# A change to a kernel

A Trainium2 kernel in Tile. Each change is traced through the code before it is run; then its result is given, and at the end why.

## The inputs

From the reference program:

~~~python
D_MODEL = 1024
BATCH = 1
SEQ = 1024
DEPTH = 1
NSA_HEADS = 8
NSA_KV_HEADS = 2
NSA_HEAD_DIM = 64
NSA_GROUP = NSA_HEADS // NSA_KV_HEADS
NSA_WIDTH = NSA_HEADS * NSA_HEAD_DIM
NSA_KV_WIDTH = NSA_KV_HEADS * NSA_HEAD_DIM
CMP_BLOCK = 32
CMP_STRIDE = 16
CMP_HIDDEN = 256
SEL_BLOCK = 64
N_SELECT = 8
WINDOW = 512
QUERY_BLOCK = 64
GDN_HEADS = 4
GDN_HEAD_DIM = 128
GDN_WIDTH = GDN_HEADS * GDN_HEAD_DIM
GDN_CONV = 4
GDN_CHUNK = 64
MIX_WIDTH = NSA_WIDTH + GDN_WIDTH
D_FF = 2816
FFN_CONV = 3
EPS = 1e-6
SPLIT_SIZES = (NSA_WIDTH, 6 * NSA_KV_WIDTH, 3 * NSA_HEADS, 3 * GDN_WIDTH, GDN_WIDTH, GDN_HEADS, GDN_HEADS)
IN_WIDTH = sum(SPLIT_SIZES)
SPLIT_POINTS = tuple(int(v) for v in np.cumsum(SPLIT_SIZES)[:-1])
kernel_name = "hymba_nsa_gdn_convffn"
_drawn_inputs = setup_inputs
def setup_inputs(seed: int = 0) -> dict:
    key = jax.random.key(seed)
    ks = jax.random.split(key, 24)
    L = DEPTH
    f32 = jnp.float32
    nrm = lambda k, shape, scale: jax.random.normal(k, shape, f32) * scale
    dt = jnp.exp(jax.random.uniform(ks[13], (L, GDN_HEADS), f32, np.log(1e-3), np.log(1e-1)))
    return {
        "x": nrm(ks[0], (BATCH, SEQ, D_MODEL), 1.0),
        "norm_mix": 1.0 + nrm(ks[1], (L, D_MODEL), 0.02),
        "w_in": nrm(ks[2], (L, D_MODEL, IN_WIDTH), D_MODEL ** -0.5),
        "cmp_pos_k": nrm(ks[3], (L, CMP_BLOCK, NSA_HEAD_DIM), 0.1),
        "cmp_pos_v": nrm(ks[4], (L, CMP_BLOCK, NSA_HEAD_DIM), 0.1),
        "cmp_k_w1": nrm(ks[5], (L, CMP_BLOCK * NSA_HEAD_DIM, CMP_HIDDEN), (CMP_BLOCK * NSA_HEAD_DIM) ** -0.5),
        "cmp_k_b1": nrm(ks[6], (L, CMP_HIDDEN), 0.01),
        "cmp_k_w2": nrm(ks[7], (L, CMP_HIDDEN, NSA_HEAD_DIM), CMP_HIDDEN ** -0.5),
        "cmp_v_w1": nrm(ks[8], (L, CMP_BLOCK * NSA_HEAD_DIM, CMP_HIDDEN), (CMP_BLOCK * NSA_HEAD_DIM) ** -0.5),
        "cmp_v_b1": nrm(ks[9], (L, CMP_HIDDEN), 0.01),
        "cmp_v_w2": nrm(ks[10], (L, CMP_HIDDEN, NSA_HEAD_DIM), CMP_HIDDEN ** -0.5),
        "nsa_norm": 1.0 + nrm(ks[11], (L, NSA_WIDTH), 0.02),
        "gdn_conv": nrm(ks[12], (L, GDN_CONV, 3 * GDN_WIDTH), GDN_CONV ** -0.5),
        "gdn_a_log": jnp.log(jax.random.uniform(ks[14], (L, GDN_HEADS), f32, 1.0, 16.0)),
        "gdn_dt_bias": dt + jnp.log(-jnp.expm1(-dt)),
        "gdn_norm": 1.0 + nrm(ks[15], (L, GDN_HEAD_DIM), 0.02),
        "w_out": nrm(ks[16], (L, MIX_WIDTH, D_MODEL), MIX_WIDTH ** -0.5),
        "norm_ffn": 1.0 + nrm(ks[17], (L, D_MODEL), 0.02),
        "ffn_up": nrm(ks[18], (L, D_MODEL, 2 * D_FF), D_MODEL ** -0.5),
        "ffn_conv": nrm(ks[19], (L, FFN_CONV, 2 * D_FF), FFN_CONV ** -0.5),
        "ffn_down": nrm(ks[20], (L, D_FF, D_MODEL), D_FF ** -0.5),
        "norm_final": 1.0 + nrm(ks[21], (D_MODEL,), 0.02),
    }
def setup_inputs(seed=0):
    import zlib
    import numpy as np
    out = dict(_drawn_inputs(seed))
    spreads = {}
    factors = {'cmp_pos_k': 2.844,
     'cmp_k_b1': 8.0,
     'cmp_v_b1': 5.808,
     'nsa_norm': 4.494,
     'gdn_norm': 8.0,
     'norm_ffn': 4.633,
     'norm_final': 2.748}
    for name, (base, spread) in spreads.items():
        noise = np.random.default_rng([zlib.crc32(name.encode()), seed]).standard_normal(out[name].shape)
        drawn = base * np.exp(spread * noise) if base else spread * noise
        out[name] = jnp.asarray(drawn.astype(out[name].dtype))
    for name, factor in factors.items():
        out[name] = (out[name] * factor).astype(out[name].dtype)
    return out
~~~

## The kernel

This version passes the check below. Parts that the changes do not touch are left out, as marked.

~~~python
from contextlib import ExitStack
import numpy as np
import concourse.bass as bass
import concourse.tile as tile
from concourse import mybir
from concourse._compat import with_exitstack
F32 = mybir.dt.float32
F32R = mybir.dt.float32r
AF = mybir.ActivationFunctionType
ALU = mybir.AluOpType
AX = mybir.AxisListType
PSUM = bass.MemoryType.PSUM
DRAM = bass.MemoryType.DRAM
P = 128
SEQ = 1024
NT = SEQ // P
DM = 1024
NK = DM // P
D_FF = 2816
NFF = D_FF // P
EPS = 1e-6
NEG = -1.0e30
V_NMIX, V_NNSA, V_NGDN, V_NFFN = 0, 8, 12, 13
V_GCONV = 21
V_FCONV = V_GCONV + 12 * 4
V_B1 = V_FCONV + 44 * 3
V_POS = V_B1 + 4
V_END = V_POS + 32
C_ID, C_U, C_CO, C_C0, C_C1, C_GM, C_ZI = 0, 128, 256, 384, 512, 640, 704
C_WM = 960
C_CM = C_WM + 640
C_RV = C_CM + NT * 64
C_SK = C_RV + 1
C_SA = C_SK + 4 * 16
C_TL = C_SA + 4 * 16
C_END = C_TL + 256
# ... lines 37 to 69 left out
def interleave(gens, part=None):
    live = [[0, n, g] for g, n in gens]
    while live:
        e = min(live, key=lambda e: (e[0] + 0.5) / e[1])
        e[0] += 1
        if next(e[2], live) is live or (e[2] is part and e[0] >= e[1]):
            live.remove(e)
def bc(ap, axis, n):
    ap = ap.unsqueeze(axis)
    shape = list(ap.shape)
    shape[axis] = n
    return ap.broadcast_to(shape)
def split_weight(K, src, n=1024, low=None, pool=None, tags=("wh", "wl"), bufs=None):
    nc = K.nc
    raw = K.wp.tile([P, n], F32, name="w_raw", tag="raw", bufs=K.wbufs[0])
    nc.sync.dma_start(raw, src)
    pool, bufs = pool or K.wp, bufs or K.wbufs[1]
    wh = pool.tile([P, n], F32R, name="w_h", tag=tags[0], bufs=bufs)
    nc.scalar.activation(wh, raw, AF.Copy)
    wl = pool.tile([P, n], F32R, name="w_l", tag=tags[1], bufs=bufs)
    (low or nc.gpsimd).tensor_tensor(out=wl, in0=raw, in1=wh.bitcast(F32), op=ALU.subtract)
    return wh, wl
def mm3(nc, out, terms):
    n = len(terms)
    for i, (ah, al, bh, bl) in enumerate(terms):
        nc.tensor.matmul(out, ah, bh, start=(i == 0), stop=False)
        nc.tensor.matmul(out, ah, bl, start=False, stop=False)
        nc.tensor.matmul(out, al, bh, start=False, stop=(i == n - 1))
def rsqrt_col(K, out, in_, n, scale, bias):
    nc = K.nc
    nc.vector.tensor_scalar(out=out, in0=in_, scalar1=scale, scalar2=bias, op0=ALU.mult, op1=ALU.add)
    nc.gpsimd.tensor_tensor(out=out, in0=out, in1=K.mhalf[:, 0:n], op=ALU.pow)
def norm_transpose(K, b, get_tile, gain_col, pool, psum, tag, banks):
    nc = K.nc
    dst = slice(b * 512, (b + 1) * 512)
    xs = []
    ps = {}
    def transpose(k, j):
        if k not in ps:
            ps[k] = psum.tile([P, 512], F32, name="nt_ps", tag=tag)
        nc.tensor.transpose(ps[k][:, j * P:(j + 1) * P], xs[j][:, k * P:(k + 1) * P], K.ident)
    for j in range(4):
        xt = get_tile(4 * b + j)
        xn = pool.tile([P, DM], F32, name="nt_xn", tag="nt_xn", bufs=5)
        ss = pool.tile([P, 1], F32, name="nt_ss", tag="nt_ss", bufs=4)
        nc.scalar.activation(xn, xt, AF.Square, accum_out=ss)
        rs = pool.tile([P, 1], F32, name="nt_rs", tag="nt_rs", bufs=4)
        rsqrt_col(K, rs, ss, 1, 1.0 / DM, EPS)
        nc.vector.tensor_scalar(out=xn, in0=xt, scalar1=rs, scalar2=None, op0=ALU.mult)
        xs.append(xn)
        for k in range(min(NK, banks)):
            transpose(k, j)
    for k in range(NK):
        if k not in ps:
            for j in range(4):
                transpose(k, j)
        g = K.vec[:, gain_col + k:gain_col + k + 1]
        nc.scalar.activation(K.hH[:, k, dst], ps[k], AF.Copy, scale=g)
        nc.vector.scalar_tensor_tensor(out=K.hL[:, k, dst], in0=ps[k], scalar=g, in1=K.hH[:, k, dst].bitcast(F32),
                                       op0=ALU.mult, op1=ALU.subtract)
def proj_block(K, w, b):
    wh, wl = w
    ps = K.pp.tile([P, 512], F32, name="proj_ps", tag="proj")
    d = slice(b * 512, (b + 1) * 512)
    mm3(K.nc, ps, [(wh[:, k * P:(k + 1) * P], wl[:, k * P:(k + 1) * P], K.hH[:, k, d], K.hL[:, k, d])
                   for k in range(NK)])
    return ps
def gdn_gates(K, b):
# ... lines 138 to 140 left out
    t = lambda n, shape=(P, 4, 4): tp.tile(list(shape), F32, name=n, tag=n)
# ... lines 142 to 159 left out
    for kk in range(8, 0, -1):
# ... lines 161 to 170 left out
    ps = K.pg.tile([P, 4, 16], F32, name="g_ps", tag="ga", bufs=K.gab)
# ... lines 172 to 176 left out
    pt = K.pg.tile([16, P], F32, name="g_pt", tag="ga", bufs=K.gab)
# ... lines 178 to 181 left out
def gdn_pre(K, t):
    nc = K.nc
    st = Ctx()
    tok = slice(t * P, (t + 1) * P)
    kq = K.gl.tile([P, 2, 4, P], F32, name="kq", tag="kq", bufs=3)
    nc.sync.dma_start(kq, K.d_kqv[:, 0:2, :, tok])
    hs = slice(t * 4, (t + 1) * 4)
    sm = K.gs.tile([P, 8, 4], F32, name="sm", tag="sm", bufs=6)
    sq = K.gt.tile([P, 8, P], F32, name="sq", tag="junk")
    nc.scalar.activation(sq, kq.rearrange("p w h t -> p (w h) t"), AF.Square)
    ug = K.gt.tile([P, 4, 64], F32, name="ug", tag="ug")
    nc.gpsimd.tensor_tensor(out=ug, in0=bc(K.gmask, 1, 4), in1=bc(K.g[:, hs], 2, 64), op=ALU.mult)
    nd = K.pg.tile([P, 264], F32, name="nd_ps", tag="ga", bufs=K.gab)
# ... lines 195 to 198 left out
    dt = K.gt.tile([P, 4, 64], F32, name="dt", tag="dt", bufs=2)
# ... lines 200 to 205 left out
    kk = K.pg.tile([P, 4, 2, 64], F32, name="kk_ps", tag="ga", bufs=K.gab)
# ... lines 207 to 210 left out
    B = K.gp.tile([P, 4, 64], F32, name="B", tag="B")
# ... lines 212 to 216 left out
    at = K.gp.tile([P, 4, 64], F32, name="at", tag="at")
    nc.vector.tensor_tensor(out=at, in0=kk[:, :, 1, :], in1=dt, op=ALU.mult)
    nc.gpsimd.tensor_tensor(out=at, in0=at, in1=bc(K.gmask, 1, 4), op=ALU.mult)
    st.kq, st.at, st.B, st.sm = kq, at, B, sm
    return st
def gdn_scale(K, t, st):
    nc = K.nc
    tok = slice(t * P, (t + 1) * P)
    hs = slice(t * 4, (t + 1) * 4)
    sm = st.sm
    vT = K.gl.tile([P, 4, P], F32, name="vT", tag="vT", bufs=1)
    nc.sync.dma_start(vT, K.d_kqv[:, 2, :, tok])
    gb = K.gl.tile([P, 4, P], F32, name="gb", tag="gb", bufs=1)
    nc.sync.dma_start(gb, bc(K.d_eg[t * 4:(t + 1) * 4, :], 0, P))
    def tr(src):
        ps = K.pg.tile([P, 4, P], F32, name="tr_ps", tag="ga", bufs=K.gab)
        for h in range(4):
            nc.tensor.transpose(ps[:, h, :], src[:, h, :], K.ident)
        return ps
# ... lines 236 to 238 left out
    kp = tr(st.kq[:, 0])
    keg = K.gp.tile([P, 4, P], F32, name="keg", tag="keg", bufs=3)
    nc.vector.tensor_tensor(out=keg, in0=kp, in1=bc(K.eg[:, hs], 2, P), op=ALU.mult)
    kt = K.gp.tile([P, 4, P], F32, name="kt", tag="kt")
    nc.vector.tensor_tensor(out=kt, in0=kp, in1=bc(sm[:, 4, :], 2, P), op=ALU.mult)
    vp = tr(vT)
    vv = K.gp.tile([P, 4, P], F32, name="vv", tag="vv")
    nc.vector.tensor_tensor(out=vv, in0=vp, in1=bc(sm[:, 3, :], 2, P), op=ALU.mult)
    wq = K.gp.tile([P, 4, 2 * P], F32, name="wq", tag="wq")
    nc.gpsimd.tensor_tensor(out=wq[:, :, 64:192], in0=st.kq[:, 1], in1=gb, op=ALU.mult)
    st.kt, st.wq, st.keg, st.vv = kt, wq, keg, vv
def gdn_blocks(K, p):
    nc = K.nc
    db, dz = K.d_blk[p % 2], K.d_z[p % 2]
    bb = K.gt.tile([P, 32, 32], F32, name="bb", tag="bb")
    nc.sync.dma_start(bb, bc(db.rearrange("t b h j i -> (t b h) j i"), 1, 4))
    z = K.gt.tile([P, 8, 32], F32, name="zb", tag="zb")
    nc.vector.tensor_copy(z, K.zinit)
    for j in range(31):
        na, n = min(8, j + 1), 31 - j
        tmp = K.gt.tile([P, 8, 32], F32, name="ztmp", tag="ztmp", bufs=2)
# ... lines 260 to 264 left out
def gdn_solve(K, t, st):
# ... lines 266 to 274 left out
    qps = K.pg.tile([P, 4, 32], F32, name="q_ps", tag="gb", bufs=K.gbb)
# ... lines 276 to 281 left out
    xps = K.pg.tile([P, 4, 32], F32, name="x_ps", tag="gb", bufs=K.gbb)
# ... lines 283 to 289 left out
    ups = K.pg.tile([P, 4, P], F32, name="u_ps", tag="gb", bufs=K.gbb)
    for h in range(4):
        nc.tensor.matmul(ups[:, h, :], Z[:, h, :], vv[:, h, :], start=True, stop=True)
    wps = K.pg.tile([P, 4, P], F32, name="w_ps", tag="gb", bufs=K.gbb)
# ... lines 294 to 298 left out
    st.u = vv
def gdn_scan(K, t, st):
    nc = K.nc
    o = st.u
    o2 = K.ps.tile([P, 4, P], F32, name="o_ps", tag="so")
    for c in range(2):
        r = slice(64 * c, 64 * c + 64)
        ro = slice(64 - 64 * c, 128 - 64 * c)
        m = K.ps.tile([P, 4, P], F32, name="m_ps", tag="sm")
        for h in range(4):
            nc.tensor.matmul(m[:, h, :], st.wq[:, h, c * P:(c + 1) * P], K.S[:, h, :], start=True, stop=True)
        vn = K.gt.tile([P, 4, P], F32, name="vn", tag="vn")
        nc.vector.tensor_tensor(out=vn[r], in0=st.u[r], in1=m[r], op=ALU.subtract)
        nc.scalar.activation(o[r], m[ro], AF.Copy)
        S = K.gt.tile([P, 4, P], F32, name="S", tag="S", bufs=2)
        nc.gpsimd.tensor_tensor(out=S, in0=K.S, in1=bc(K.egl[:, c, t * 4:(t + 1) * 4], 2, P), op=ALU.mult)
        s2 = K.ps.tile([P, 4, P], F32, name="s_ps", tag="ss")
# ... lines 316 to 320 left out
        K.S = S
    nc.vector.tensor_tensor(out=o, in0=o, in1=o2, op=ALU.add)
    st.o = o
def gdn_out(K, t, st):
    nc = K.nc
    sm, o = st.sm, st.o
    junk = K.gt.tile([P, 8, P], F32, name="junk3", tag="junk")
# ... lines 328 to 334 left out
    ps = K.pg.tile([P, 4, P], F32, name="ot_ps", tag="gb", bufs=K.gbb)
    for h in range(4):
        nc.tensor.transpose(ps[:, h, :], o[:, h, :], K.ident)
    tok = slice(t * P, (t + 1) * P)
    mx = K.gl.tile([P, 4, P], F32, name="zT", tag="zT", bufs=1)
# ... lines 340 to 342 left out
def conv_block(K, ct, b):
    nc = K.nc
    which, h = ct // 4, ct % 4
    ps = proj_block(K, split_weight(K, K.A["w_gdn"][ct]), b)
    raw = K.scr.tile([P, 3 + 512], F32, name="cv_raw", tag="cv_raw")
# ... lines 348 to 355 left out
    acc = K.scr.tile([P, 512], F32, name="cv_acc", tag="cv_acc")
    nc.scalar.activation(acc, ps, AF.Copy, scale=tap(3))
# ... lines 358 to 360 left out
    th = K.scr.tile([P, 512], F32, name="cv_th", tag="cv_th")
# ... lines 362 to 364 left out
def value_block(K, b, ws, pool, psum):
    nc = K.nc
    for i in range(4 * b, 4 * b + 4):
        ps = psum.tile([P, 288], F32, name="vg_ps", tag="vg")
        tok = slice(i * P, (i + 1) * P)
# ... lines 370 to 375 left out
        vs = pool.tile([P, 256], F32, name="vs", tag="vs")
        nc.scalar.activation(vs, ps[:, 0:256], AF.Copy)
        nc.sync.dma_start(K.d_v[:, i, :], vs)
        nc.vector.tensor_copy(K.G[:, i, :], ps[:, 256:288])
def value_weights(K, pool):
    return [split_weight(K, K.A["w_vg"][:, j * 864:j * 864 + n * 288], n * 288, pool=pool, tags=("vh", "vl"), bufs=3)
            for j, n in enumerate((3, 3, 2))]
def z_tile(K, h):
    nc = K.nc
    w = split_weight(K, K.A["w_z"][h])
    for b in range(2):
        ps = proj_block(K, w, b)
        th = K.scr.tile([P, 512], F32, name="z_th", tag="cv_th")
        nc.scalar.activation(th, ps, AF.Tanh, scale=0.5)
        nc.vector.scalar_tensor_tensor(out=th, in0=th, scalar=1.0, in1=ps, op0=ALU.add, op1=ALU.mult)
        nc.sync.dma_start(K.d_z_act[:, h, b * 512:(b + 1) * 512], th)
def phase_in(K, ctx):
    nc, tc, A = K.nc, K.tc, K.A
    K.pp = ctx.enter_context(tc.tile_pool(name="pp", bufs=2, space=PSUM))
    hp = ctx.enter_context(tc.tile_pool(name="hT", bufs=1, side="right"))
    K.hH = hp.tile([P, NK, SEQ], F32R, name="hH")
    K.hL = hp.tile([P, NK, SEQ], F32R, name="hL")
    with tc.block(schedule_with_timeline_sim=True):
        with ExitStack() as st:
            px = st.enter_context(tc.tile_pool(name="px", bufs=4, space=PSUM))
            pv = st.enter_context(tc.tile_pool(name="pv", bufs=2, space=PSUM))
            xp = st.enter_context(tc.tile_pool(name="xp", bufs=1, side="right"))
            def get_x(i):
                xt = xp.tile([P, DM], F32, name="xt", tag="xt", bufs=4)
                nc.sync.dma_start(xt, A["x"][i * P:(i + 1) * P, :])
                return xt
            xs = [get_x(i) for i in range(4)]
            load_constants(K)
            ws = value_weights(K, st.enter_context(tc.tile_pool(name="vw", bufs=3, side="right")))
            vsp = st.enter_context(tc.tile_pool(name="vs", bufs=2, side="right"))
# ... lines 411 to 414 left out
        K.scr = scr.enter_context(tc.tile_pool(name="scr", bufs=2, side="right"))
        with ExitStack() as st:
            K.pg = st.enter_context(tc.tile_pool(name="pg", bufs=2, space=PSUM))
            K.ps = st.enter_context(tc.tile_pool(name="psc", bufs=1, space=PSUM))
            mk = lambda n, b: st.enter_context(tc.tile_pool(name=n, bufs=b, side="right"))
            K.gl, K.gp, K.gs, K.gt, gx = mk("gl", 2), mk("gp", K.gpb), mk("gsm", 1), mk("gt", 1), mk("gx", 1)
            K.Zx = []
            for i in range(2):
                K.Zx.append(gx.tile([P, 4, P], F32, name=f"Zx{i}"))
            K.zt = gx.tile([P, 4, 32], F32, name="zt")
            K.qs = gx.tile([P, 4, 32], F32, name="qs")
            for tl in K.Zx + [K.qs]:
                nc.gpsimd.memset(tl, 0.0)
            K.tail = gx.tile([P, 12, 3], F32, name="tail")
            S = K.gt.tile([P, 4, P], F32, name="S", tag="S", bufs=2)
# ... lines 430 to 463 left out
        mk = lambda n, b, **kw: K.lctx.enter_context(tc.tile_pool(name=n, bufs=b, **kw))
        kp, vp, K.aq = mk("ks", 1), mk("vst", 1), mk("aq", 2)
        K.kst = [[kp.tile([P, SEQ], F32R, name=f"kst{w}{g}") for g in range(2)] for w in range(2)]
        K.vst = vp.tile([P, NT, 2, 2, P], F32R, name="vst")
        K.cat = vp.tile([P, C_END - C_WM], F32, name="cat")
        nc.sync.dma_start(K.cat, A["consts"][:, C_WM:])
        vr = scr.enter_context(tc.tile_pool(name="vraw", bufs=4, side="right"))
        for j in range(4):
            raw = vr.tile([P, 2, 2, 2, 64], F32, name="v_raw", tag="v_raw")
# ... lines 473 to 479 left out
        K.q0 = [query_parts(K, i) for i in range(2)]
        K.wo = out_weights(K, 0)
def evac_q(K, c):
    w = split_weight(K, K.A["w_q"][c])
    for b in range(2):
        ps = proj_block(K, w, b)
        q = K.scr.tile([P, 512], F32, name="q_s", tag="cv_th")
        K.nc.scalar.activation(q, ps, AF.Copy, scale=0.125)
        K.nc.sync.dma_start(K.d_q[:, c, b * 512:(b + 1) * 512], q)
def evac_k(K, which):
    nc = K.nc
    w = split_weight(K, K.A["w_ks"][which])
    for b in range(2):
        ps = proj_block(K, w, b)
        for g in range(2):
            ks = K.kst[which][g][:, b * 512:(b + 1) * 512]
            src = ps[64 * g:64 * g + 64, :]
            nc.scalar.activation(ks[0:64], src, AF.Copy)
            nc.vector.tensor_tensor(out=ks[64:128], in0=src, in1=ks[0:64].bitcast(F32), op=ALU.subtract)
def compress(K, which, pool):
    nc, A = K.nc, K.A
    w = split_weight(K, A["w_kc"][which])
    T = pool.tile([P, 8, 130], F32, name="cmp_T", tag="cmp_T", bufs=1)
    for b in range(2):
        ps = proj_block(K, w, b)
        for h in range(2):
            v = ps[64 * h:64 * h + 64, :].rearrange("p (n m r) -> p r m n", m=8, r=2)
            for r in range(2):
                o = T[64 * r:64 * r + 64, :, 64 * h + 32 * b:64 * h + 32 * b + 32]
                if r == 0:
                    nc.scalar.activation(o, v[:, r], AF.Copy)
                else:
                    nc.vector.tensor_copy(o, v[:, r])
    pos = K.vec[:, V_POS + 16 * which:V_POS + 16 * which + 16]
    nc.gpsimd.tensor_copy(T[:, :, 128:130], pos.rearrange("p (m r) -> p m r", r=2))
    x = pool.tile([P, 2, P], F32, name="cmp_x", tag="cmp_x", bufs=1)
    bias = pool.tile([P, 2], F32, name="cmp_b", tag="cmp_b", bufs=1)
    th = pool.tile([P, 2, P], F32, name="cmp_t", tag="cmp_t", bufs=1)
    for j in range(2):
        hp = K.pp.tile([P, 129], F32, name="cmp_ps", tag="proj")
        for o in range(2):
            w1 = K.wp.tile([P, 8, P], F32, name="w1_raw", tag="raw", bufs=K.wbufs[0])
            nc.sync.dma_start(w1, A["w1"][which, j, :, o])
            for m in range(8):
                nc.tensor.matmul(hp, w1[:, m, :], T[:, m, o:o + 129], start=(o + m == 0), stop=(o + m == 8))
        xj, tj = x[:, j, :], th[:, j, :]
        b1 = K.vec[:, V_B1 + 2 * which + j:V_B1 + 2 * which + j + 1]
# ... lines 527 to 533 left out
    w2 = pool.tile([P, 2, 64], F32, name="w2", tag="w2", bufs=1)
    nc.sync.dma_start(w2, A["w2"][which])
    if which == 0:
        kp = K.pp.tile([64, P], F32, name="kc_ps", tag="proj")
        for j in range(2):
            nc.tensor.matmul(kp, w2[:, j, :], x[:, j, :], start=(j == 0), stop=(j == 1))
        for h in range(2):
            src = kp[:, 64 * h:64 * h + 64]
            nc.scalar.activation(K.kc[0:64, h], src, AF.Copy, scale=0.5)
            nc.vector.scalar_tensor_tensor(out=K.kc[64:128, h], in0=src, scalar=0.5, in1=K.kc[0:64, h].bitcast(F32),
                                           op0=ALU.mult, op1=ALU.subtract)
    else:
        for h in range(2):
            vp = K.pp.tile([64, 64], F32, name="vc_ps", tag="proj")
            for j in range(2):
                nc.tensor.matmul(vp, x[:, j, 64 * h:64 * h + 64], w2[:, j, :], start=(j == 0), stop=(j == 1))
            nc.scalar.activation(K.vc[:, h, 0:64], vp, AF.Copy, scale=0.5)
            nc.vector.scalar_tensor_tensor(out=K.vc[:, h, 64:128], in0=vp, scalar=0.5,
                                           in1=K.vc[:, h, 0:64].bitcast(F32), op0=ALU.mult, op1=ALU.subtract)
def query_parts(K, i):
    nc = K.nc
    tok = slice(i * P, (i + 1) * P)
    qT = K.aq.tile([P, 4, P], F32, name="qT", tag="qT")
    nc.sync.dma_start(qT, K.d_q[:, :, tok])
    qH = K.aq.tile([P, 2, 4, P], F32R, name="qH", tag="qH")
    qL = K.aq.tile([P, 2, 4, P], F32R, name="qL", tag="qL")
    for par in range(2):
        src = qT[64 * par:64 * par + 64]
        for half in (par, 1 - par):
            d = slice(64 * half, 64 * half + 64)
            nc.scalar.activation(qH[d, par], src, AF.Copy)
        own = qH[64 * par:64 * par + 64, par].bitcast(F32)
        for half in range(2):
            d = slice(64 * half, 64 * half + 64)
            nc.gpsimd.tensor_tensor(out=qL[d, par], in0=src, in1=own, op=ALU.subtract)
    return qH, qL
def scores(K, i, g, q, U):
    nc = K.nc
    qH = lambda h: q[0][:, h % 2, 2 * g + h // 2, :]
    qL = lambda h: q[1][:, h % 2, 2 * g + h // 2, :]
    sums = K.asm.tile([P, 3, 4], F32, name="sums", tag="sums")
    nmax = K.asm.tile([P, 3, 4], F32, name="nmax", tag="nmax")
    fac = K.asm.tile([P, 3, 4], F32, name="fac", tag="fac")
    gates = K.sig[:, i, 12 * g:12 * g + 12].rearrange("p (h c) -> p c h", c=3)
    yield
    sc = K.p_s.tile([P, 4, 64], F32, name="sc_ps", tag="s")
    for h in range(4):
        nc.tensor.matmul(sc[:, h, :], qH(h), K.kc[:, g, :], start=True, stop=False)
        nc.tensor.matmul(sc[:, h, :], qL(h), K.kc[:, g, :], start=False, stop=True)
    pc = K.ap.tile([P, 4, 64], F32, name="pc", tag="pc", bufs=2)
    cmask = K.cat[:, C_CM - C_WM + i * 64:C_CM - C_WM + (i + 1) * 64]
# ... lines 585 to 594 left out
    if i >= 4:
        imp = K.asm.tile([P, 65], F32, name="imp", tag="imp")
        nc.gpsimd.memset(imp[:, 0:1], 0.0)
        nc.vector.tensor_reduce(out=imp[:, 1:65], in_=pc.rearrange("p h n -> p n h"), axis=AX.X, op=ALU.add)
        s = K.asm.tile([P, 16], F32, name="score", tag="score")
        nc.vector.tensor_reduce(out=s, in_=imp[:, 0:64].rearrange("p (j m) -> p j m", m=4), axis=AX.X, op=ALU.add)
        nc.vector.tensor_tensor(out=s, in0=s, in1=imp[:, 4:65:4], op=ALU.add)
        cs = slice((i - 4) * 16, (i - 3) * 16)
        nc.vector.tensor_tensor(out=s, in0=s, in1=K.cat[:, C_SK - C_WM:C_SA - C_WM][:, cs], op=ALU.mult)
        nc.vector.tensor_tensor(out=s, in0=s, in1=K.cat[:, C_SA - C_WM:C_TL - C_WM][:, cs], op=ALU.add)
        gt = K.asm.tile([P, 16, 16], F32, name="gt", tag="gt", bufs=1)
        eq = K.asm.tile([P, 16, 16], F32, name="eq", tag="eq", bufs=1)
# ... lines 607 to 612 left out
        bm = K.asm.tile([P, 16], F32, name="bm", tag="bm")
        nc.vector.tensor_reduce(out=bm, in_=gt, axis=AX.X, op=ALU.add)
        nc.vector.tensor_scalar(out=bm, in0=bm, scalar1=7.5, scalar2=NEG, op0=ALU.is_gt, op1=ALU.mult)
    (nc.vector if i < 4 else nc.gpsimd).tensor_tensor(out=pc, in0=pc, in1=bc(gates[:, 0, :], 2, 64), op=ALU.mult)
    yield
    wm = K.cat[:, 0:640]
    def branch(which, lo, hi, h, parts):
        n = hi - lo
        nm_ = "p_sel" if which else "p_win"
        p = K.ap.tile([P, 1024 if which else 640], F32, name=nm_, tag=nm_, bufs=K.abufs[which])[:, 0:n]
# ... lines 623 to 626 left out
        step = (n // P + nch - 1) // nch * P if not which else 512
        while c0 < hi:
            c1 = min(hi, c0 + step)
            ps = K.p_s.tile([P, c1 - c0], F32, name="s_ps", tag="s")
            ks = K.kst[0 if which else 1][g]
            nc.tensor.matmul(ps, qH(h), ks[:, c0:c1], start=True, stop=False)
            nc.tensor.matmul(ps, qL(h), ks[:, c0:c1], start=False, stop=True)
            for (a, b, m) in parts:
                a, b = max(a, c0), min(b, c1)
                if a >= b:
                    continue
                o, ii, mm = p[:, a - lo:b - lo], ps[:, a - c0:b - c0], m(a, b)
                if len(mm.shape) == 3:
                    o = o.rearrange("p (j k) -> p j k", k=64)
                    ii = ii.rearrange("p (j k) -> p j k", k=64)
                nc.vector.tensor_tensor_reduce(out=o, in0=ii, in1=mm, op0=ALU.add, op1=ALU.min, scale=-1.0,
                                               scalar=(-NEG if first else nm), accum_out=nm)
                first = False
            c0 = c1
        nc.scalar.activation(p, p, AF.Exp, scale=-1.0, bias=nm, accum_out=sums[:, 2 - which, h:h + 1])
        return p
    hi = (i + 1) * P
    lo = max(0, i - 4) * P
    off = 640 - (hi - lo)
    pw, pn = [], []
    for h in range(4):
        pw.append(branch(0, lo, hi, h, [(lo, hi, lambda a, b: wm[:, off + a - lo:off + b - lo])]))
        yield
    if i < 4:
        parts = [(0, hi, lambda a, b: wm[:, 640 - hi + a:640 - hi + b])]
    else:
        parts = [(0, i * P, lambda a, b: bc(bm[:, a // 64:b // 64], 2, 64)),
                 (i * P, hi, lambda a, b: wm[:, 512:640])]
    nc.vector.reciprocal(fac[:, 2, :], sums[:, 2, :])
    nc.vector.tensor_tensor(out=fac[:, 2, :], in0=fac[:, 2, :], in1=gates[:, 2, :], op=ALU.mult)
    for h in range(4):
        K.scale_eng[0][h](pw[h], fac[:, 2, h:h + 1])
    for h in range(4):
        pn.append(branch(1, 0, hi, h, parts))
        yield
    nc.vector.reciprocal(fac[:, 1, :], sums[:, 1, :])
    nc.vector.tensor_tensor(out=fac[:, 1, :], in0=fac[:, 1, :], in1=gates[:, 1, :], op=ALU.mult)
# ... lines 669 to 671 left out
def values(K, i, g, U):
    nc = K.nc
    pc, pw, pn, lo = U.pc, U.pw, U.pn, U.lo
    po = K.p_o.tile([P, 4, P], F32, name="po", tag="po")
    jobs = [([pc[:, h, :] for h in range(4)], K.vc[:, g, :], 64)]
    for k in range(lo // P, i + 1):
        jobs.append(([pw[h][:, k * P - lo:(k + 1) * P - lo] for h in range(4)], K.vst[:, k, 1, g, :], P))
    for k in range(i + 1):
        jobs.append(([pn[h][:, k * P:(k + 1) * P] for h in range(4)], K.vst[:, k, 0, g, :], P))
    for n, (src, v, kk) in enumerate(jobs):
        pt = K.p_t.tile([P, 4, P], F32, name="pt", tag="pt")
        for h in range(4):
            nc.tensor.transpose(pt[0:kk, h, :], src[h], K.ident)
        ph = K.ap.tile([P, 4, P], F32R, name="ph", tag="ph", bufs=3)
        pl = K.ap.tile([P, 4, P], F32R, name="pl", tag="pl", bufs=3)
        nc.scalar.activation(ph[0:kk], pt[0:kk], AF.Copy)
        nc.vector.tensor_tensor(out=pl[0:kk], in0=pt[0:kk], in1=ph[0:kk].bitcast(F32), op=ALU.subtract)
        nc.tensor.matmul(po, v, ph[0:kk], start=(n == 0), stop=False)
        nc.tensor.matmul(po, v, pl[0:kk], start=False, stop=(n == len(jobs) - 1))
        yield
    hh = K.ap.tile([64, 2, 4, P], F32, name="po_s", tag="po_s", bufs=1)
    for j in range(2):
        nc.scalar.activation(hh[:, j], po[64 * j:64 * j + 64], AF.Copy)
    e2 = nc.vector if i < 4 else nc.gpsimd
    for par in range(2):
        e2.tensor_tensor(out=U.oT[64 * par:64 * par + 64, 2 * g:2 * g + 2, :], in0=hh[:, 0, par::2, :],
                                in1=hh[:, 1, par::2, :], op=ALU.add)
def nsa_norm(K, i, o):
    nc = K.nc
    e2 = nc.vector if i < 4 else nc.gpsimd
    sq = K.an.tile([P, 4, P], F32, name="sq", tag="sq")
    nc.scalar.activation(sq, o, AF.Square)
    e2.tensor_tensor(out=sq[:, 0:2], in0=sq[:, 0:2], in1=sq[:, 2:4], op=ALU.add)
    e2.tensor_tensor(out=sq[:, 0], in0=sq[:, 0], in1=sq[:, 1], op=ALU.add)
    yield
    ps = K.p_s.tile([P, 1], F32, name="nrm_ps", tag="s")
    nc.tensor.matmul(ps, sq[:, 0], K.ones[:, 0:1], start=True, stop=True)
    r1 = K.an.tile([P, 1], F32, name="r1", tag="r1")
    rsqrt_col(K, r1, ps, 1, 1.0 / 512.0, EPS)
    dg = K.an.tile([P, P], F32, name="dg", tag="dg")
    e2.tensor_scalar(out=dg, in0=K.ident, scalar1=r1, scalar2=1.0, op0=ALU.mult, op1=ALU.mult)
    yield
    rp = K.p_s.tile([P, P], F32, name="rs_ps", tag="s")
    nc.tensor.matmul(rp, K.ones, dg, start=True, stop=True)
    rs = K.an.tile([P, P], F32, name="rs", tag="rs")
    nc.scalar.activation(rs, rp, AF.Copy)
    tok = slice(i * P, (i + 1) * P)
    e2.tensor_tensor(out=o, in0=o, in1=bc(rs, 1, 4), op=ALU.mult)
    for c in range(4):
        g = K.vec[:, V_NNSA + c:V_NNSA + c + 1]
        e2.tensor_scalar(out=K.mix[:, c, tok], in0=o[:, c], scalar1=g, scalar2=1.0, op0=ALU.mult, op1=ALU.mult)
def out_weights(K, n):
    return [split_weight(K, K.A["w_out"][n, kp]) for kp in (2, 3)]
def out_gdn(K, pool, psum):
    nc = K.nc
    for n in range(2):
        ws = out_weights(K, n) if n else K.wo
        for i in range(NT):
            raw = pool.tile([P, 4, P], F32, name="mraw", tag="mraw", bufs=1)
            nc.sync.dma_start(raw, K.d_mix[i])
            mh = pool.tile([P, 2, 4, P], F32R, name="mg", tag="mg", bufs=1)
            nc.scalar.activation(mh[:, 0], raw, AF.Copy)
            nc.gpsimd.tensor_tensor(out=mh[:, 1], in0=raw, in1=mh[:, 0].bitcast(F32), op=ALU.subtract)
            ps = psum.tile([P, 512], F32, name="og_ps", tag="og")
            mm3(nc, ps, [(mh[:, 0, k], mh[:, 1, k], ws[k // 2][0][:, (k % 2) * 512:(k % 2) * 512 + 512],
                          ws[k // 2][1][:, (k % 2) * 512:(k % 2) * 512 + 512]) for k in range(4)])
            y = pool.tile([P, 512], F32, name="og", tag="og", bufs=1)
            nc.scalar.activation(y, ps, AF.Copy)
            nc.sync.dma_start(K.d_x1[i, :, n * 512:n * 512 + 512], y)
            yield
def phase_attend(K, ctx):
    nc, tc = K.nc, K.tc
    mk = lambda n, b, **kw: ctx.enter_context(tc.tile_pool(name=n, bufs=b, **kw))
    K.asm, K.ap, K.an = mk("asm", 2, side="right"), mk("ap", 1, side="right"), mk("an", 1, side="right")
    K.abufs = (8, 8)
    def on_pool(p, f):
        nc.gpsimd.tensor_scalar(out=p, in0=p, scalar1=f, scalar2=1.0, op0=ALU.mult, op1=ALU.mult)
    def on_act(p, f):
        nc.scalar.activation(p, p, AF.Copy, scale=f)
    def on_dve(p, f):
        nc.vector.tensor_scalar(out=p, in0=p, scalar1=f, scalar2=None, op0=ALU.mult)
    K.scale_eng = ((on_pool, on_pool, on_pool, on_pool), (on_pool, on_pool, on_pool, on_pool))
    K.p_s = mk("p_s", 3, space=PSUM)
    K.p_t = mk("p_t", 3, space=PSUM)
    K.p_o = mk("p_o", 1, space=PSUM)
    og = out_gdn(K, mk("og", 1, side="right"), mk("p_g", 1, space=PSUM))
    old, q, qn, oT, norm = None, *K.q0, None, None
    for n in range(2 * NT + 1):
        new = None
        todo = []
        if n < 2 * NT:
            i, g = n // 2, n % 2
            new = Ctx()
            new.i, new.g = i, g
            if g == 0:
                if i:
                    q = qn
                if 0 < i < NT - 1:
                    qn = query_parts(K, i + 1)
                oT = K.an.tile([P, 4, P], F32, name="oT", tag="oT", bufs=2)
            new.oT = oT
            todo.append((scores(K, i, g, q, new), 11))
        if old is not None:
            todo.append((values(K, old.i, old.g, old), 1 + min(5, old.i + 1) + old.i + 1))
        if norm is not None:
            todo.append((norm, 3))
            norm = None
        todo.append((og, 1 if n < 2 * NT else 20))
        interleave(todo, og)
        if old is not None and old.g == 1:
            norm = nsa_norm(K, old.i, old.oT)
        old = new
    interleave([(norm, 3)])
def phase_out(K):
    nc, tc, A = K.nc, K.tc, K.A
    with ExitStack() as st:
        xp = st.enter_context(tc.tile_pool(name="xo", bufs=2, side="right"))
        po = st.enter_context(tc.tile_pool(name="po4", bufs=4, space=PSUM))
        px = st.enter_context(tc.tile_pool(name="pn2", bufs=4, space=PSUM))
        ws = [[split_weight(K, A["w_out"][0, kp]) for kp in range(2)],
              [split_weight(K, A["w_out"][1, kp], pool=xp, tags=("oh", "ol"), bufs=2) for kp in range(2)]]
        for i in range(NT):
            tok = slice(i * P, (i + 1) * P)
            mh = xp.tile([P, 4, P], F32R, name="mh", tag="mh")
            ml = xp.tile([P, 4, P], F32R, name="ml", tag="ml")
            nc.scalar.activation(mh, K.mix[:, :, tok], AF.Copy)
            nc.vector.tensor_tensor(out=ml, in0=K.mix[:, :, tok], in1=mh.bitcast(F32), op=ALU.subtract)
            xr = xp.tile([P, 2, DM], F32, name="x_res", tag="x_res")
            nc.sync.dma_start(xr[:, 0], A["x"][tok, :])
            nc.sync.dma_start(xr[:, 1], K.d_x1[i])
            nc.gpsimd.tensor_tensor(out=xr[:, 0], in0=xr[:, 0], in1=xr[:, 1], op=ALU.add)
            for n in range(2):
                cs = slice(n * 512, n * 512 + 512)
                ps = po.tile([P, 512], F32, name="out_ps", tag="out")
                mm3(nc, ps, [(mh[:, k], ml[:, k], ws[n][k // 2][0][:, (k % 2) * 512:(k % 2) * 512 + 512],
                              ws[n][k // 2][1][:, (k % 2) * 512:(k % 2) * 512 + 512]) for k in range(4)])
                nc.vector.tensor_tensor(out=K.x1[:, i, cs], in0=ps, in1=xr[:, 0, cs], op=ALU.add)
            if i % 4 == 3:
                norm_transpose(K, i // 4, lambda j: K.x1[:, j, :], V_NFFN, xp, px, "px", 4)
def phase_ffn(K, ctx, out):
    nc, tc, A = K.nc, K.tc, K.A
    cv = ctx.enter_context(tc.tile_pool(name="fconv", bufs=1, side="right"))
    K.pp = ctx.enter_context(tc.tile_pool(name="fpp", bufs=2, space=PSUM))
    pd = ctx.enter_context(tc.tile_pool(name="fpd", bufs=4, space=PSUM))
    def conv_tile(ct):
        wh, wl = split_weight(K, A["w_up"][ct], low=nc.gpsimd)
        ps = K.pp.tile([P, SEQ], F32, name="proj_ps", tag="proj")
        for b in range(2):
            d = slice(b * 512, (b + 1) * 512)
            mm3(nc, ps[:, d], [(wh[:, k * P:(k + 1) * P], wl[:, k * P:(k + 1) * P], K.hH[:, k, d], K.hL[:, k, d])
                               for k in range(NK)])
        raw = cv.tile([P, 2 + SEQ], F32, name="f_raw", tag="f_raw", bufs=2)
        nc.gpsimd.memset(raw[:, 0:2], 0.0)
        nc.scalar.activation(raw[:, 2:], ps, AF.Copy)
        tap = lambda j: K.vec[:, V_FCONV + ct * 3 + j:V_FCONV + ct * 3 + j + 1]
        acc = cv.tile([P, SEQ], F32, name="f_acc", tag="f_acc", bufs=3)
        nc.scalar.activation(acc, ps, AF.Copy, scale=tap(2))
        for j in (1, 0):
            nc.vector.scalar_tensor_tensor(out=acc, in0=raw[:, j:j + SEQ], scalar=tap(j), in1=acc,
                                           op0=ALU.mult, op1=ALU.add)
        return acc
    def down(parts):
        for i in range(NT):
            tok = slice(i * P, (i + 1) * P)
            for n in range(2):
                cs = slice(n * 512, n * 512 + 512)
                ps = pd.tile([P, 512], F32, name="dn_ps", tag="dn")
                mm3(nc, ps, [(gh[:, tok], gl[:, tok], wh[:, cs], wl[:, cs]) for gh, gl, wh, wl in parts])
                nc.vector.tensor_tensor(out=K.x1[:, i, cs], in0=ps, in1=K.x1[:, i, cs], op=ALU.add)
    parts = []
    for f in range(NFF):
        ga = conv_tile(f)
        if len(parts) == 2:
            down(parts)
            parts = []
        nc.scalar.activation(ga, ga, AF.Silu)
        up = conv_tile(NFF + f)
        nc.vector.tensor_tensor(out=ga, in0=ga, in1=up, op=ALU.mult)
        gh = cv.tile([P, SEQ], F32R, name="g_h", tag="g_h", bufs=3)
        gl = cv.tile([P, SEQ], F32R, name="g_l", tag="g_l", bufs=3)
        nc.scalar.activation(gh, ga, AF.Copy)
        nc.gpsimd.tensor_tensor(out=gl, in0=ga, in1=gh.bitcast(F32), op=ALU.subtract)
        wh, wl = split_weight(K, A["w_down"][f], low=nc.vector, pool=cv, tags=("dh", "dl"), bufs=2)
        parts.append((gh, gl, wh, wl))
    down(parts)
    nf = cv.tile([P, DM], F32, name="nf")
    nc.sync.dma_start(nf, A["norm_final"].broadcast_to([P, DM]))
    for i in range(NT):
        y = cv.tile([P, DM], F32, name="y", tag="f_acc", bufs=3)
        ss = cv.tile([P, 1], F32, name="ss", tag="ss", bufs=4)
        nc.scalar.activation(y, K.x1[:, i, :], AF.Square, accum_out=ss)
        rs = cv.tile([P, 1], F32, name="rs", tag="rs", bufs=4)
        rsqrt_col(K, rs, ss, 1, 1.0 / DM, EPS)
        nc.vector.scalar_tensor_tensor(out=y, in0=K.x1[:, i, :], scalar=rs, in1=nf, op0=ALU.mult, op1=ALU.mult)
        nc.sync.dma_start(out[i * P:(i + 1) * P, :], y)
def load_constants(K):
    nc, A = K.nc, K.A
    nc.sync.dma_start(K.cst[:, 0:P], A["consts"][:, 0:P])
    nc.sync.dma_start(K.vec, A["vec"])
    nc.sync.dma_start(K.cst[:, P:], A["consts"][:, P:C_WM])
    nc.sync.dma_start(K.hv, A["headvec"].broadcast_to([P, 8]))
    nc.vector.tensor_scalar(out=K.ngdn, in0=K.vec[:, V_NGDN:V_NGDN + 1], scalar1=0.5, scalar2=None, op0=ALU.mult)
def open_common(K, ctx):
    nc, tc, A = K.nc, K.tc, K.A
    cp = ctx.enter_context(tc.tile_pool(name="const", bufs=1))
    K.cst = cp.tile([P, C_WM], F32, name="cst")
    K.vec = cp.tile([P, V_END], F32, name="vec")
    K.hv = cp.tile([P, 8], F32, name="hv")
    K.ident = K.cst[:, C_ID:C_ID + P]
    K.gmask = K.cst[:, C_GM:C_GM + 64]
    K.zinit = K.cst[:, C_ZI:C_ZI + 256].rearrange("p (a i) -> p a i", a=8)
    K.mhalf = cp.tile([P, 8], F32, name="mhalf")
    nc.vector.memset(K.mhalf, -0.5)
    K.phalf = cp.tile([P, 8], F32, name="phalf")
    nc.vector.memset(K.phalf, 0.5)
    K.ngdn = cp.tile([P, 1], F32, name="ngdn")
    K.G = cp.tile([P, NT, 32], F32, name="G")
    K.sig = cp.tile([P, NT, 28], F32, name="sig")
    for n in ("g", "eg", "egd"):
        setattr(K, n, cp.tile([P, 32], F32, name=n))
    K.kc = cp.tile([P, 2, 64], F32R, name="kc")
    K.vc = cp.tile([64, 2, P], F32R, name="vc")
    K.ones = cp.tile([P, P], F32, name="ones")
    nc.vector.memset(K.ones, 1.0)
    K.egl = cp.tile([P, 2, 32], F32, name="egl")
    dp = ctx.enter_context(tc.tile_pool(name="dram", bufs=1, space=DRAM))
    K.d_kqv = dp.tile([P, 3, 4, SEQ], F32, name="d_kqv")
    K.d_q = dp.tile([P, 4, SEQ], F32, name="d_q")
    K.d_z_act = dp.tile([P, 4, SEQ], F32, name="d_z_act")
    K.d_mix = dp.tile([NT, P, 4, P], F32, name="d_mix")
    K.d_x1 = dp.tile([NT, P, DM], F32, name="d_x1")
    K.d_v = dp.tile([P, NT, 256], F32, name="d_v")
    K.d_eg = dp.tile([32, P], F32, name="d_eg")
    K.d_blk = [dp.tile([2, 4, 4, 32, 32], F32, name=f"d_blk{i}") for i in range(2)]
    K.d_z = [dp.tile([2, 4, 4, 32, 32], F32, name=f"d_z{i}") for i in range(2)]
    K.wp = ctx.enter_context(tc.tile_pool(name="wp", bufs=2, side="right"))
    K.wbufs = (2, 2)
@with_exitstack
def tile_hymba(ctx: ExitStack, tc: tile.TileContext, A, out, dbg=None):
    K = Ctx()
    K.nc, K.tc, K.A, K.dbg = tc.nc, tc, A, dbg
    K.gprio = 1200
    K.gab, K.gbb = 1, 2
    K.gpb = 4
    open_common(K, ctx)
    with ExitStack() as mix:
        with ExitStack() as K.lctx:
            with ExitStack() as st:
                phase_in(K, st)
            ma = mix.enter_context(tc.tile_pool(name="mixa", bufs=1, side="right"))
            K.mix = ma.tile([P, 4, SEQ], F32, name="mix")
            with ExitStack() as st:
                phase_attend(K, st)
        x1p = ctx.enter_context(tc.tile_pool(name="x1", bufs=1))
        K.x1 = x1p.tile([P, NT, DM], F32, name="x1")
        h2 = ctx.enter_context(tc.tile_pool(name="h2", bufs=1))
        K.hH = h2.tile([P, NK, SEQ], F32R, name="h2H")
        K.hL = h2.tile([P, NK, SEQ], F32R, name="h2L")
        phase_out(K)
    phase_ffn(K, ctx, out)
def lay_out(inp):
    f = lambda n: np.asarray(inp[n])
    out = {}
    out["x"] = f("x").reshape(SEQ, DM)
    w = f("w_in")[0].reshape(NK, P, 3360).transpose(1, 0, 2)
    cols = lambda c0, n: w[:, :, c0:c0 + n]
    tiles = lambda c0, n: np.stack([cols(c0 + i * P, P).reshape(P, NK * P) for i in range(n)])
    out["w_q"] = tiles(0, 4)
    out["w_kc"] = tiles(512, 2)
    out["w_ks"] = np.stack([tiles(768, 1)[0], tiles(1024, 1)[0]])
    out["w_vg"] = np.concatenate([cols(896, 128), cols(1152, 152), cols(3352, 8)], axis=2).reshape(P, NK * 288)
    out["w_gdn"] = tiles(1304, 12)
    out["w_z"] = tiles(2840, 4)
    v = np.empty((P, V_END), np.float32)
    v[:, V_NMIX:V_NMIX + 8] = f("norm_mix").reshape(8, P).T
    v[:, V_NNSA:V_NNSA + 4] = f("nsa_norm").reshape(4, P).T
    v[:, V_NGDN] = f("gdn_norm")[0]
    v[:, V_NFFN:V_NFFN + 8] = f("norm_ffn").reshape(8, P).T
    v[:, V_GCONV:V_FCONV] = f("gdn_conv")[0].reshape(4, 12, P).transpose(2, 1, 0).reshape(P, 48)
    v[:, V_FCONV:V_B1] = f("ffn_conv")[0].reshape(3, 44, P).transpose(2, 1, 0).reshape(P, 132)
    v[:, V_B1:V_B1 + 2] = f("cmp_k_b1")[0].reshape(2, P).T
    v[:, V_B1 + 2:V_B1 + 4] = f("cmp_v_b1")[0].reshape(2, P).T
    for i, n in enumerate(("cmp_pos_k", "cmp_pos_v")):
        v[:, V_POS + 16 * i:V_POS + 16 * i + 16] = (
            f(n)[0].reshape(2, 8, 2, 64).transpose(2, 3, 1, 0).reshape(P, 16))
    out["vec"] = v
    w1 = lambda n: f(n)[0].reshape(2, 8, P, 2, P).transpose(3, 2, 0, 1, 4)
    out["w1"] = np.stack([w1("cmp_k_w1"), w1("cmp_v_w1")])
    w2 = lambda n: f(n)[0].reshape(2, P, 64).transpose(1, 0, 2)
    out["w2"] = np.stack([w2("cmp_k_w2"), w2("cmp_v_w2")])
    out["w_out"] = f("w_out")[0].reshape(4, 2, P, 2, 512).transpose(3, 0, 2, 1, 4).reshape(2, 4, P, 1024)
    out["w_up"] = f("ffn_up")[0].reshape(NK, P, 44, P).transpose(2, 1, 0, 3).reshape(44, P, NK * P)
    out["w_down"] = f("ffn_down")[0].reshape(NFF, P, DM)
    out["norm_final"] = f("norm_final").reshape(1, DM)
    out["headvec"] = np.concatenate([f("gdn_a_log")[0], f("gdn_dt_bias")[0]]).reshape(1, 8)
    out["consts"] = shape_constants()
    return {k: np.ascontiguousarray(a) for k, a in out.items()}
_OUTS = [((SEQ, DM), "float32")]
def kernel(**inputs):
# ... lines 971 to 973 left out
    arrays, A = {}, {}
    for name, a in lay_out(inputs).items():
        arrays[f"in_{name}_dram"] = a
        A[name] = nc.dram_tensor(f"in_{name}_dram", a.shape, mybir.dt.from_np(a.dtype), kind="ExternalInput").ap()
    out = nc.dram_tensor("out_0_dram", (SEQ, DM), F32, kind="ExternalOutput").ap()
# ... lines 979 to 983 left out
~~~

## The check

Each version is built for the chip and then run in the instruction-level simulator with its race detector on. The run must end, and the outputs must be finite and agree with the reference within bounds. A version can fail by a data race, a semaphore race, a deadlock, NaN or inf, wrong values, a read of memory that it has not written, or a refusal by the build. The simulator fills memory that was never written with NaN and refuses most reads of bytes that still belong to an earlier tile. Tile gives a tile its slot at its first write; tiles of one tag take their slots in the order in which the code first writes them, while other ready work may be reordered; a deadlock over slots is found when the kernel is built.

## Change 1, to the kernel above

~~~diff
--- before.py
+++ after.py
@@ -553,19 +553,14 @@
 def query_parts(K, i):
     nc = K.nc
     tok = slice(i * P, (i + 1) * P)
-    qT = K.aq.tile([P, 4, P], F32, name="qT", tag="qT")
-    nc.sync.dma_start(qT, K.d_q[:, :, tok])
+    qT = K.aq.tile([P, 2, 4, P], F32, name="qT", tag="qT", bufs=1)
+    for par in range(2):
+        for half in range(2):
+            nc.sync.dma_start(qT[64 * half:64 * half + 64, par], K.d_q[64 * par:64 * par + 64, :, tok])
     qH = K.aq.tile([P, 2, 4, P], F32R, name="qH", tag="qH")
     qL = K.aq.tile([P, 2, 4, P], F32R, name="qL", tag="qL")
-    for par in range(2):
-        src = qT[64 * par:64 * par + 64]
-        for half in (par, 1 - par):
-            d = slice(64 * half, 64 * half + 64)
-            nc.scalar.activation(qH[d, par], src, AF.Copy)
-        own = qH[64 * par:64 * par + 64, par].bitcast(F32)
-        for half in range(2):
-            d = slice(64 * half, 64 * half + 64)
-            nc.gpsimd.tensor_tensor(out=qL[d, par], in0=src, in1=own, op=ALU.subtract)
+    nc.scalar.activation(qH, qT, AF.Copy)
+    nc.gpsimd.tensor_tensor(out=qL, in0=qT, in1=qH.bitcast(F32), op=ALU.subtract)
     return qH, qL
 def scores(K, i, g, q, U):
     nc = K.nc
@@ -682,6 +677,16 @@
         pt = K.p_t.tile([P, 4, P], F32, name="pt", tag="pt")
         for h in range(4):
             nc.tensor.transpose(pt[0:kk, h, :], src[h], K.ident)
+        nat = K.native[0 if i < 4 else 1]
+        if nat and (n + i + g) % nat[0] < nat[1]:
+            pf = K.ap.tile([P, 4, P], F32, name="pf", tag="ph", bufs=3)
+            if nat[2]:
+                nc.scalar.activation(pf[0:kk], pt[0:kk], AF.Copy)
+            else:
+                nc.vector.tensor_copy(pf[0:kk], pt[0:kk])
+            nc.tensor.matmul(po, v.bitcast(F32), pf[0:kk], start=(n == 0), stop=(n == len(jobs) - 1))
+            yield
+            continue
         ph = K.ap.tile([P, 4, P], F32R, name="ph", tag="ph", bufs=3)
         pl = K.ap.tile([P, 4, P], F32R, name="pl", tag="pl", bufs=3)
         nc.scalar.activation(ph[0:kk], pt[0:kk], AF.Copy)
@@ -715,29 +720,42 @@
     nc.tensor.matmul(rp, K.ones, dg, start=True, stop=True)
     rs = K.an.tile([P, P], F32, name="rs", tag="rs")
     nc.scalar.activation(rs, rp, AF.Copy)
-    tok = slice(i * P, (i + 1) * P)
     e2.tensor_tensor(out=o, in0=o, in1=bc(rs, 1, 4), op=ALU.mult)
     for c in range(4):
         g = K.vec[:, V_NNSA + c:V_NNSA + c + 1]
-        e2.tensor_scalar(out=K.mix[:, c, tok], in0=o[:, c], scalar1=g, scalar2=1.0, op0=ALU.mult, op1=ALU.mult)
+        e2.tensor_scalar(out=o[:, c], in0=o[:, c], scalar1=g, scalar2=1.0, op0=ALU.mult, op1=ALU.mult)
+    nc.sync.dma_start(K.d_nsa[i], o)
 def out_weights(K, n):
     return [split_weight(K, K.A["w_out"][n, kp]) for kp in (2, 3)]
-def out_gdn(K, pool, psum):
-    nc = K.nc
+def out_proj(K, pool, psum, wpool):
+    nc = K.nc
+    def load(src):
+        raw = pool.tile([P, 4, P], F32, name="mraw", tag="mraw", bufs=2)
+        nc.sync.dma_start(raw, src)
+        mh = pool.tile([P, 2, 4, P], F32R, name="mg", tag="mg", bufs=2)
+        nc.scalar.activation(mh[:, 0], raw, AF.Copy)
+        nc.gpsimd.tensor_tensor(out=mh[:, 1], in0=raw, in1=mh[:, 0].bitcast(F32), op=ALU.subtract)
+        return mh
+    def step(i, n, mh, ws, src):
+        dst = K.d_x1[i, :, n * 512:n * 512 + 512]
+        y = pool.tile([P, 512], F32, name="og", tag="og", bufs=2)
+        nc.sync.dma_start(y, src)
+        ps = psum.tile([P, 512], F32, name="og_ps", tag="og")
+        mm3(nc, ps, [(mh[:, 0, k], mh[:, 1, k], ws[k // 2][0][:, (k % 2) * 512:(k % 2) * 512 + 512],
+                      ws[k // 2][1][:, (k % 2) * 512:(k % 2) * 512 + 512]) for k in range(4)])
+        nc.vector.tensor_tensor(out=y, in0=ps, in1=y, op=ALU.add)
+        nc.sync.dma_start(dst, y)
     for n in range(2):
         ws = out_weights(K, n) if n else K.wo
         for i in range(NT):
-            raw = pool.tile([P, 4, P], F32, name="mraw", tag="mraw", bufs=1)
-            nc.sync.dma_start(raw, K.d_mix[i])
-            mh = pool.tile([P, 2, 4, P], F32R, name="mg", tag="mg", bufs=1)
-            nc.scalar.activation(mh[:, 0], raw, AF.Copy)
-            nc.gpsimd.tensor_tensor(out=mh[:, 1], in0=raw, in1=mh[:, 0].bitcast(F32), op=ALU.subtract)
-            ps = psum.tile([P, 512], F32, name="og_ps", tag="og")
-            mm3(nc, ps, [(mh[:, 0, k], mh[:, 1, k], ws[k // 2][0][:, (k % 2) * 512:(k % 2) * 512 + 512],
-                          ws[k // 2][1][:, (k % 2) * 512:(k % 2) * 512 + 512]) for k in range(4)])
-            y = pool.tile([P, 512], F32, name="og", tag="og", bufs=1)
-            nc.scalar.activation(y, ps, AF.Copy)
-            nc.sync.dma_start(K.d_x1[i, :, n * 512:n * 512 + 512], y)
+            step(i, n, load(K.d_mix[i]), ws, K.A["x"][i * P:(i + 1) * P, n * 512:n * 512 + 512])
+            yield
+    ws = [[split_weight(K, K.A["w_out"][0, kp]) for kp in range(2)],
+          [split_weight(K, K.A["w_out"][1, kp], pool=wpool, tags=("oh", "ol"), bufs=2) for kp in range(2)]]
+    for i in range(NT):
+        mh = load(K.d_nsa[i])
+        for n in range(2):
+            step(i, n, mh, ws[n], K.d_x1[i, :, n * 512:n * 512 + 512])
             yield
 def phase_attend(K, ctx):
     nc, tc = K.nc, K.tc
@@ -754,7 +772,7 @@
     K.p_s = mk("p_s", 3, space=PSUM)
     K.p_t = mk("p_t", 3, space=PSUM)
     K.p_o = mk("p_o", 1, space=PSUM)
-    og = out_gdn(K, mk("og", 1, side="right"), mk("p_g", 1, space=PSUM))
+    og = out_proj(K, mk("og", 1, side="right"), mk("p_g", 1, space=PSUM), mk("wn", 1, side="right"))
     old, q, qn, oT, norm = None, *K.q0, None, None
     for n in range(2 * NT + 1):
         new = None
@@ -776,38 +794,24 @@
         if norm is not None:
             todo.append((norm, 3))
             norm = None
-        todo.append((og, 1 if n < 2 * NT else 20))
+        todo.append((og, 2))
         interleave(todo, og)
         if old is not None and old.g == 1:
             norm = nsa_norm(K, old.i, old.oT)
         old = new
     interleave([(norm, 3)])
-def phase_out(K):
-    nc, tc, A = K.nc, K.tc, K.A
+    for _ in og:
+        pass
+def phase_norm(K):
+    nc, tc = K.nc, K.tc
     with ExitStack() as st:
         xp = st.enter_context(tc.tile_pool(name="xo", bufs=2, side="right"))
-        po = st.enter_context(tc.tile_pool(name="po4", bufs=4, space=PSUM))
         px = st.enter_context(tc.tile_pool(name="pn2", bufs=4, space=PSUM))
-        ws = [[split_weight(K, A["w_out"][0, kp]) for kp in range(2)],
-              [split_weight(K, A["w_out"][1, kp], pool=xp, tags=("oh", "ol"), bufs=2) for kp in range(2)]]
-        for i in range(NT):
-            tok = slice(i * P, (i + 1) * P)
-            mh = xp.tile([P, 4, P], F32R, name="mh", tag="mh")
-            ml = xp.tile([P, 4, P], F32R, name="ml", tag="ml")
-            nc.scalar.activation(mh, K.mix[:, :, tok], AF.Copy)
-            nc.vector.tensor_tensor(out=ml, in0=K.mix[:, :, tok], in1=mh.bitcast(F32), op=ALU.subtract)
-            xr = xp.tile([P, 2, DM], F32, name="x_res", tag="x_res")
-            nc.sync.dma_start(xr[:, 0], A["x"][tok, :])
-            nc.sync.dma_start(xr[:, 1], K.d_x1[i])
-            nc.gpsimd.tensor_tensor(out=xr[:, 0], in0=xr[:, 0], in1=xr[:, 1], op=ALU.add)
-            for n in range(2):
-                cs = slice(n * 512, n * 512 + 512)
-                ps = po.tile([P, 512], F32, name="out_ps", tag="out")
-                mm3(nc, ps, [(mh[:, k], ml[:, k], ws[n][k // 2][0][:, (k % 2) * 512:(k % 2) * 512 + 512],
-                              ws[n][k // 2][1][:, (k % 2) * 512:(k % 2) * 512 + 512]) for k in range(4)])
-                nc.vector.tensor_tensor(out=K.x1[:, i, cs], in0=ps, in1=xr[:, 0, cs], op=ALU.add)
-            if i % 4 == 3:
-                norm_transpose(K, i // 4, lambda j: K.x1[:, j, :], V_NFFN, xp, px, "px", 4)
+        def get_x(i):
+            nc.sync.dma_start(K.x1[:, i, :], K.d_x1[i])
+            return K.x1[:, i, :]
+        for b in range(2):
+            norm_transpose(K, b, get_x, V_NFFN, xp, px, "px", 4)
 def phase_ffn(K, ctx, out):
     nc, tc, A = K.nc, K.tc, K.A
     cv = ctx.enter_context(tc.tile_pool(name="fconv", bufs=1, side="right"))
@@ -899,6 +903,7 @@
     K.d_q = dp.tile([P, 4, SEQ], F32, name="d_q")
     K.d_z_act = dp.tile([P, 4, SEQ], F32, name="d_z_act")
     K.d_mix = dp.tile([NT, P, 4, P], F32, name="d_mix")
+    K.d_nsa = dp.tile([NT, P, 4, P], F32, name="d_nsa")
     K.d_x1 = dp.tile([NT, P, DM], F32, name="d_x1")
     K.d_v = dp.tile([P, NT, 256], F32, name="d_v")
     K.d_eg = dp.tile([32, P], F32, name="d_eg")
@@ -913,13 +918,13 @@
     K.gprio = 1200
     K.gab, K.gbb = 1, 2
     K.gpb = 4
+    K.native = (None, None)
+    K.mgp = 0
     open_common(K, ctx)
     with ExitStack() as mix:
         with ExitStack() as K.lctx:
             with ExitStack() as st:
                 phase_in(K, st)
-            ma = mix.enter_context(tc.tile_pool(name="mixa", bufs=1, side="right"))
-            K.mix = ma.tile([P, 4, SEQ], F32, name="mix")
             with ExitStack() as st:
                 phase_attend(K, st)
         x1p = ctx.enter_context(tc.tile_pool(name="x1", bufs=1))
@@ -927,7 +932,7 @@
         h2 = ctx.enter_context(tc.tile_pool(name="h2", bufs=1))
         K.hH = h2.tile([P, NK, SEQ], F32R, name="h2H")
         K.hL = h2.tile([P, NK, SEQ], F32R, name="h2L")
-        phase_out(K)
+        phase_norm(K)
     phase_ffn(K, ctx, out)
 def lay_out(inp):
     f = lambda n: np.asarray(inp[n])
~~~

### Trace

1. Hunks, in order.
- `query_parts`: `qT` becomes `[P, 2, 4, P]` with `bufs=1`, filled by four DMAs; one ACT copy and one Pool subtract replace the loops.
- `values`: a `pf` branch under `K.native`, tag "ph".
- `nsa_norm`: the gain is applied in place on `o`, then `K.d_nsa[i]` is written by DMA; `K.mix` goes.
- `out_gdn` becomes `out_proj`: `load`, `step`, double-buffered mraw/mg/og, and a second stage that reads `K.d_nsa[i]` and adds into `K.d_x1`.
- `phase_attend`: new pool `wn`, `og` gets 2 turns per trip, and the rest is drained after the final norm.
- `phase_out` becomes `phase_norm`, which loads `K.x1` from `K.d_x1`.
- New DRAM tile `d_nsa`; `K.native`, `K.mgp`; `mixa` removed.

2. `query_parts`. For par=1, half=0, `qT[0:64, 1]` receives `d_q[64:128, :, tok]`. The old code put rows 64*par of the same source into both halves of `qH[:, par]`, so the layout agrees. The four DMAs cover both halves and both par values, hence the whole tile is written before the ACT copy. The Pool subtract reads two SBUF tensors and writes SBUF, which is legal. One slot of 4096 bytes equals the former two of 2048; the second call's DMAs follow the release by the first call's copy and subtract. Closed.

3. `values`. `nat = K.native[0 if i < 4 else 1]` is `None` in both cases, so `if nat and ...` never enters and `pf` is never made. Nothing changes here.

4. Space in `phase_attend`, bytes per partition, from printed lines.
- Left: constants 9536 with padding to 32, kst 16384, vst 16384, cat 6176, aq 4096+8192+8192; together 68960.
- Right: wp 24576; ap 2048+20480+32768+6144+6144+4096 = 71680; an 7200; asm 3264; og 4096+8192+4096 = 16384; wn 4 x 4096 = 16384; together 139488.
- The sum is 208448. The Trainium skill's SBUF page gives about 208 KiB usable, so about 4400 remain. Lines left out of `scores` could add small tiles, which cannot be judged; the printed lines fit.

5. PSUM and operands in `out_proj`. p_s 3, p_t 3, p_o 1 and p_g 1 make 8 banks, as before. `tensor_tensor(out=y, in0=ps, in1=y)` on VectorE has one PSUM input, and `y` was filled by DMA from `src`. Legal.

6. Weight slots. `K.wo` takes both wh/wl slots. `out_weights(K, 1)` is called after the eighth step, when all matmuls on `K.wo` have been issued; the n=0 pair of the second stage follows the last use of `out_weights(K, 1)`, and its other pair sits in `wn`. First writes come in code order and each waits only on earlier work. No cycle appears.

7. `K.d_x1` across steps. The first stage writes `K.d_x1[i, :, half]` from `x` plus the GDN product; the second stage reads the same slice and writes it back. Both accesses are traced on one DRAM tile with the write first, so Tile puts semaphores between them. That matters, because the Trainium skill's DMA page says two DMAs on one queue are not ordered without a completion wait. Closed.

8. Who writes `K.d_nsa[i]` before `load(K.d_nsa[i])`? The trace order must be counted. In `interleave`, `og` is dropped when `e[0] >= e[1]`, so `todo.append((og, 2))` gives exactly two `next` calls per trip. The first stage yields 2 x 8 = 16 times, so it fills trips n=0..7. Call 17, the first of trip 8, begins `load(K.d_nsa[0])`. Each row takes two calls, so row r is loaded in the first call of trip 8+r.

9. When is row r written? `old` in trip n is pair n-1; `old.g == 1` with `old.i` = r happens at n = 2r+2, where the norm generator is made at the trip's end. It is run in trip 2r+3.
- r=0: write in trip 3, load in trip 8.
- r=3: write in trip 9, load in trip 11.
- r=4: write in trip 11, load in trip 12.
- r=5: write and load both in trip 13.
- r=6: write in trip 15, load in trip 14.
- r=7: write in the final `interleave([(norm, 3)])`, load in trip 15.

10. Trip 13 in detail. The selection key is `(e[0] + 0.5) / e[1]`. The norm's turns fall at 1/6, 1/2 and 5/6; og's at 1/4 and 3/4. `nsa_norm` has two `yield`s, and `nc.sync.dma_start(K.d_nsa[i], o)` is in the third section, at 5/6. The load is at 1/4, so row 5 is also read before its write is traced.

11. Could the scheduler or a dependency put the write first? Tile derives dependencies from the traced order, so a read traced before a write becomes a write-after-read edge: the write waits for the read. No other line writes `d_nsa` at rows 5, 6 or 7. The DMA into `mraw` for those rows therefore takes bytes never written, which the simulator fills with NaN. The closing `for _ in og: pass` does not help: 17 trips x 2 = 34 calls exceed the 32 yields, so nothing is left when the last norm has run.

12. `phase_norm`. `get_x` writes the whole row of `K.x1` by DMA before ACT reads it, and later `down` uses the same rows. Every `K.d_x1` row is written in the first stage. Apart from values inherited from step 11, this is sound.

13. Ranking. The early loads of `d_nsa` rows 5 to 7 are fixed by the trace order and so happen on every schedule; the space margin of step 4 is only tight. The unwritten read comes before any NaN it sends through the projection to `out`. The forecast is a read of never-written memory, first at row 5.

Verdict before the run: it reads memory that it has not written, or goes out of bounds (chance of passing: 4 in 100).

### Result

The version produced NaN or inf.

~~~text
NonfiniteError: d_nsa_82 has 65536 nan elements, 100%
~~~

## Trying a fix

Steps 8 to 11 found this fault. The 65536 NaN elements of `d_nsa_82` are one whole `[P, 4, P]` row, 128 x 4 x 128, and row 5 is the first read early. A repair must trace each load after its norm; `og`'s turn count sets that.

~~~diff
--- before.py
+++ after.py
@@ -795,5 +795,5 @@
             todo.append((norm, 3))
             norm = None
-        todo.append((og, 2))
+        todo.append((og, 2 if n < 12 else 1))
         interleave(todo, og)
         if old is not None and old.g == 1:
~~~

Trips 0 to 11 make 24 calls and trips 12 to 16 make calls 25 to 29. Rows 4, 5 and 6 load in trips 12, 14 and 16, after norms in 11, 13 and 15. Row 7 loads at call 31, in the drain after the last norm. Rows 0 to 3 keep their safe trips. No tile or pool grows; weight order is unchanged. The remaining risk is wrong values hidden behind the NaN. Chance of passing: 90 in 100.

The patched version passed the check.

The run confirms that this order passes; the patched version was not run on a chip. The patch cures the fault: all eight loads of `K.d_nsa` now follow their writes in the traced order. The last three projection steps are now traced after the last norm.

## Why change 1 failed

The deciding rule is traced order: Tile derives dependencies from the order in which the code emits the accesses, so a read traced before its write makes the write wait. At two turns per trip the loads of rows 5, 6 and 7 of `K.d_nsa` are traced before their writes. Before the change, the rows that `og` loaded came only from `K.d_mix`, written in `phase_in`, and `phase_out` read `K.mix` after the last norm. A chip would be harmed too (not run): the projection would use whatever bytes DRAM held.

The trace in hindsight. Steps 8 to 11 decided it. The recount agrees on 32 yields and gives about 4400 bytes spare in SBUF for the printed lines. Step 8's "exactly two" calls per trip and step 11's 34 calls are the turns allotted: the 33rd call, in trip 16, ends the generator, so that trip has one call, 33 are made in all, and the conclusions of both steps stand. Step 13 and the verdict had the right cause but the wrong class of failure: they forecast a report of unwritten memory, and the result is NaN or inf. The SBUF doubt of step 4 leaned on left-out lines of `scores`; a run that got as far as simulated values shows that the build found space. Step 6's weight slots likewise raised no deadlock in the build. The trace named no second fault, and the patched version passed without another repair.

To carry over. When the code that reads a tile is interleaved with the code that writes it, tabulate for every part of the tile where its write and its read are traced, down to the turn order where both fall in one trip, through the last part.
